# A change to a kernel

A Trainium2 kernel in raw Bass. Each change is traced through the code before it is run; then its result is given, and at the end why.

## The inputs

From the reference program:

~~~python
D_MODEL = 1024
BATCH = 1
SEQ = 1024
DEPTH = 1
CTX_LEN = 256
GRID_W = 64
A_HEADS = 4
A_HEAD_DIM = 128
A_WIDTH = A_HEADS * A_HEAD_DIM
A_CHUNK = 64
B_GROUPS = 4
B_GROUP_DIM = 128
B_WIDTH = B_GROUPS * B_GROUP_DIM
C_GROUPS = 4
C_GROUP_DIM = 128
C_WIDTH = C_GROUPS * C_GROUP_DIM
SGU_CHUNK = 128
ROWS_PER_CHUNK = SGU_CHUNK // GRID_W
N_BRANCH = 3
A_IN = 4 * A_WIDTH
IN_COLS = A_IN + A_WIDTH + B_WIDTH + 2 * C_WIDTH + N_BRANCH * D_MODEL
N_EXPERTS = 16
D_EXPERT = 1024
CAPACITY_FACTOR = 2
EPS = 1e-6
LB_FLOOR = 1e-20
kernel_name = 'hybrid_hgrn2_fourier_sgu_ecmoe_diffusion_block'
_drawn_inputs = setup_inputs
def setup_inputs(seed: int = 0) -> dict:
    key = jax.random.key(seed)
    ks = jax.random.split(key, 18)
    nrm = lambda k, shape, s: jax.random.normal(k, shape, jnp.float32) * s
    return {
        'x': nrm(ks[0], (BATCH, SEQ, D_MODEL), 1.0),
        'c': nrm(ks[1], (BATCH, D_MODEL), 1.0),
        'ctx': nrm(ks[2], (BATCH, CTX_LEN, D_MODEL), 1.0),
        'c_ctx': nrm(ks[3], (D_MODEL,), 1.0),
        'ada_w': nrm(ks[4], (DEPTH, D_MODEL, 6 * D_MODEL), 0.5 * D_MODEL ** -0.5),
        'ada_b': nrm(ks[5], (DEPTH, 6 * D_MODEL), 0.02),
        'norm_w': 1.0 + nrm(ks[6], (DEPTH, 4, D_MODEL), 0.05),
        'w_in': nrm(ks[7], (DEPTH, D_MODEL, IN_COLS), D_MODEL ** -0.5),
        'hgrn_lb_raw': nrm(ks[8], (2, DEPTH, A_WIDTH), 0.5),
        'hgrn_gnorm_w': 1.0 + nrm(ks[9], (DEPTH, A_HEAD_DIM), 0.05),
        'sgu_w': nrm(ks[10], (DEPTH, C_GROUPS, SGU_CHUNK, SGU_CHUNK), SGU_CHUNK ** -0.5),
        'sgu_b': 1.0 + nrm(ks[11], (DEPTH, C_GROUPS, SGU_CHUNK), 0.05),
        'sgu_norm_w': 1.0 + nrm(ks[12], (DEPTH, C_GROUPS, C_GROUP_DIM), 0.05),
        'w_branch': nrm(ks[13], (DEPTH, N_BRANCH, A_WIDTH, D_MODEL), A_WIDTH ** -0.5),
        'w_out': nrm(ks[14], (DEPTH, D_MODEL, D_MODEL), D_MODEL ** -0.5),
        'router_w': nrm(ks[15], (DEPTH, D_MODEL, N_EXPERTS), D_MODEL ** -0.5),
        'exp_w13': nrm(ks[16], (DEPTH, N_EXPERTS, D_MODEL, 2 * D_EXPERT), D_MODEL ** -0.5),
        'exp_w2': nrm(ks[17], (DEPTH, N_EXPERTS, D_EXPERT, D_MODEL), D_EXPERT ** -0.5),
    }
def setup_inputs(seed=0):
    import zlib
    import numpy as np
    out = dict(_drawn_inputs(seed))
    spreads = {}
    factors = {'ctx': 64.0, 'c_ctx': 42.942, 'sgu_b': 2.945, 'sgu_norm_w': 2.947, 'hgrn_gnorm_w': 2.765}
    for name, (base, spread) in spreads.items():
        noise = np.random.default_rng([zlib.crc32(name.encode()), seed]).standard_normal(out[name].shape)
        drawn = base * np.exp(spread * noise) if base else spread * noise
        out[name] = __import__('jax').numpy.asarray(drawn.astype(out[name].dtype))
    for name, factor in factors.items():
        out[name] = (out[name] * factor).astype(out[name].dtype)
    return out
~~~

## The kernel

This version passes the check below. Parts that the changes do not touch are left out, as marked.

~~~python
import math
from contextlib import ExitStack
import numpy as np
import concourse.bass as bass
from concourse import mybir
ALU = mybir.AluOpType
ACT = mybir.ActivationFunctionType
AX = mybir.AxisListType
F32 = mybir.dt.float32
F32R = mybir.dt.float32r
U32 = mybir.dt.uint32
U8 = mybir.dt.uint8
P = 128
D = 1024
T = 1024
TC = 256
H = 4
HD = 128
AW = H * HD
NE = 16
CAP = 2 * T // NE
NK = D // P
NT = T // P
NTC = TC // P
HALF = 512
EPS = 1e-6
# ... lines 27 to 38 stand in the diff
    w = 2 * np.pi / T
    parts = [np.cos(w * ((t * even) % T)), np.sin(w * ((t * even[1:-1]) % T)),
             np.cos(w * ((t * odd) % T)), np.sin(w * ((t * odd) % T))]
# ... lines 42 to 52 left out
        self.banks, self.full, self.sems = banks, full, drained
        self.keys, self.count, self.n = {}, {e: 0 for e in drained}, 0
        self.jobs = []
    def plan(self, key, consumer):
        assert key not in self.keys, key
        self.count[consumer] += 1
        self.keys[key] = self.n
        self.jobs.append((consumer, self.count[consumer]))
        self.n += 1
    def bank(self, key):
        return self.banks[self.keys[key] % len(self.banks)]
# ... lines 64 to 68 left out
    def filled(self, key):
        return self.full, self.keys[key] + 1
    def freed(self, key):
        return self.sems[self.jobs[self.keys[key]][0]]
    def drained(self, key):
        consumer, count = self.jobs[self.keys[key]]
        return self.sems[consumer], count
def schedule():
    steps = [("small",)]
# ... lines 78 to 83 left out
    for h in range(H):
# ... lines 85 to 91 left out
        if h + 1 < H:
            steps += [("prepare", h + 1)]
        steps += [("kv", h), ("out", h)]
# ... lines 95 to 124 stand in the diff
        def sem(name):
            return stack.enter_context(nc.semaphore(name))
        space = -(-nc.sbuf_base // 32) * 32
        sb("fence", [P, 49152])
        AT_H, AT_W, AT_V, AT_OA, AT_A, AT_B = 0, 8192, 20480, 28672, 32768, 40960
# ... lines 130 to 142 stand in the diff
        Gt = r_v[:, NT * AW:].rearrange("p (t n) -> p t n", t=NT)
        oaT = r_oa[:].rearrange("p (h t) -> p h t", h=H)
        U = r_b[:, 7168:8192]
        totals = sb("totals", [P, 2 * NT])
        hb = []
        for r in (r_a, r_b):
            hb.append(dict(X1=r[:, 0:2048].rearrange("p (c a t) -> p c a t", c=NT, a=2),
                           X2=r[:, 2048:4096].rearrange("p (c a t) -> p c a t", c=NT, a=2),
                           F=r[:, 4096:6144],
# ... lines 152 to 156 left out
        zb = r_a[:, 0:4096].rearrange("p (t n) -> p t n", t=NT)
        tdft = r_a[:, 4096:8192].rearrange("p (t n) -> p t n", t=4)
        zfold = [r_b[:, 0:2048].rearrange("p (t n) -> p t n", t=4),
                 r_b[:, 2048:4096].rearrange("p (t n) -> p t n", t=4)]
        AB = r_b[:, 4096:8192].rearrange("p (g e n) -> p g e n", g=4, e=2)
        obT = r_a[:, 0:4096].rearrange("p (g t) -> p g t", g=4)
# ... lines 163 to 175 stand in the diff
        cols = sb("cols", [P, 20])
        gate_add = sb("gate_add", [P, 8])
# ... lines 178 to 180 left out
        csilu = sb("csilu", [P, 2, NK])
# ... lines 182 to 186 left out
        gnorm = sb("gnorm", [P, HD])
# ... lines 188 to 194 left out
        o_sb = sb("o_sb", [P, NT, HD])
# ... lines 196 to 198 left out
        wsraw = o_sb[:, 0:4, :]
        wsT = o_sb[:, 4:8, :]
# ... lines 201 to 212 stand in the diff
        aff = r_b[0:NE, 6144:7168]
        aff2 = r_b[0:NE, 7168:8192]
# ... lines 215 to 235 left out
        banks = [stack.enter_context(nc.psum_tensor(f"bank{i}", [P, 512], F32)) for i in range(8)]
        G = Psum(banks[0:4], sem("g_full"), dict(act=sem("g_drained_act"), dve=sem("g_drained_dve")))
        L = Psum(banks[4:6], sem("l_full"), dict(act=sem("l_drained_act"), dve=sem("l_drained_dve")))
        S2 = Psum(banks[6:8], sem("s_full"), dict(act=sem("s_drained_act"), dve=sem("s_drained_dve")))
        block_jobs = {}
        for st in STEPS:
# ... lines 242 to 266 left out
            elif k in ("dft", "dft2"):
                G.plan(st, "act")
# ... lines 269 to 284 stand in the diff
            elif k == "router":
                G.plan(st + (0,), "dve")
# ... lines 287 to 300 stand in the diff
            before[b] = last_in.get(SLOT[b])
            w_count[b] = w_count.get(before[b], 0) + (48 if b[0] == "z" else 16)
# ... lines 303 to 312 stand in the diff
        x_ready = sem("x_ready")
        kc_ready = sem("kc_ready")
        ctx_done = sem("ctx_done")
        s_ready = sem("s_ready")
        o_ms, o_rs, o_gated, o_ready = (sem(n) for n in ("o_ms", "o_rs", "o_gated", "o_ready"))
        fold_done, vv_done = sem("fold_done"), sem("vv_done")
        v_sq, v_ms, v_rs = sem("v_sq"), sem("v_ms"), sem("v_rs")
# ... lines 320 to 325 stand in the diff
        r_sub, r_exp, r_prob, chosen = (sem(n) for n in ("r_sub", "r_exp", "r_prob", "chosen"))
        vstep, pstep, tick = sem("dve_step"), sem("pool_step"), sem("pool_tick")
        added = sem("added")
# ... lines 329 to 338 left out
        def wcol(b):
            def cut(a, c0, n=HALF):
                return a[:, c0:c0 + n].rearrange("(k p) n -> p k n", p=P)
# ... lines 342 to 357 stand in the diff
            sp.dma_start(small[0:8, :], norm_w[0, 0, :].rearrange("(r n) -> r n", r=8)).then_inc(d_small, 16)
            sp.dma_start(small[8:12, :], sgu_b[0]).then_inc(d_small, 16)
            sp.dma_start(small[12:20, :], hgrn_lb_raw.rearrange("a d (h n) -> (a d h) n", h=H)).then_inc(d_small, 16)
# ... lines 361 to 363 left out
            n_block = [0]
            def load_block():
                i = n_block[0]
                b = BLOCKS[i]
# ... lines 368 to 383 stand in the diff
            load_block()
            for t in range(NTC):
# ... lines 386 to 397 left out
            sp.wait_ge(*S2.filled(("ctx_turn", H - 1)))
            sp.wait_ge(*G.filled(("z", H - 1, "fb", 2)))
# ... lines 400 to 428 stand in the diff
                sp.dma_start(xre[t % 2], x[0, t * P:(t + 1) * P, :]).then_inc(d_xre[t % 2], 16)
                if t >= 1:
# ... lines 431 to 434 left out
            def expert_unit(e, u):
                if u < 8:
                    c0 = (u // 2 % 2) * D + (u // 4) * HALF
                    src, k0 = exp_w13[0, e, :, c0:c0 + HALF], u % 2 * 4
                else:
                    c0 = u % 2 * HALF
                    src, k0 = exp_w2[0, e, :, c0:c0 + HALF], (u - 8) // 2 * 4
# ... lines 442 to 462 left out
        def _(pe):
            def claim(stream, key):
                if stream.reuses(key):
                    pe.wait_ge(*stream.last_drained(key))
                return stream.bank(key)
            def weights(b):
                pe.wait_ge(w_full[SLOT[b]], w_count[b])
                return wslot[SLOT[b]]
            def turn(dst, src, n=P):
                return nc.tensor.transpose(dst, src, ident[0:n, 0:n])
            def tokens_by_cols(bank, w, lhs, t, nk=NK):
                for k in range(nk):
                    mm = nc.tensor.matmul(bank[:], lhs[:, k, t * P:(t + 1) * P], w[:, k, :],
                                          start=(k == 0), stop=(k == nk - 1))
                return mm
            pe.wait_ge(ident_ready, 2)
            for st in STEPS:
# ... lines 480 to 627 left out
                elif kind == "mix":
                    _, g, j = st
# ... lines 630 to 640 left out
                elif kind == "oc_turn":
                    _, g, j = st
                    bank = claim(G, st)
                    pe.wait_ge(*G.drained(("mix", 3, 1)))
                    for t in range(4):
# ... lines 646 to 686 stand in the diff
                    for j in range(2):
                        bank = claim(G, st + (j,))
# ... lines 689 to 771 left out
        @block.scalar
        def _(act):
# ... lines 774 to 779 stand in the diff
            for st in STEPS:
                kind = st[0]
# ... lines 782 to 784 left out
                elif kind == "norm_x":
# ... lines 786 to 788 left out
                    for t in range(nt):
                        nc.scalar.activation(o_sb[:].rearrange("p a b -> p (a b)"), xbuf[g][:, t, :], ACT.Square,
                                             scale=1.0 / math.sqrt(D), accum_out=ss[:, 4 * g + t:4 * g + t + 1]).then_inc(x_ss, 1)
# ... lines 792 to 868 left out
                elif kind == "vv_norm":
                    act.wait_ge(*G.drained(("vv", NT - 1)))
                    for j in range(4):
# ... lines 872 to 874 left out
                        nc.scalar.activation(sq, vg[:, 2 * j:2 * j + 2, :], ACT.Square,
                                             scale=1.0 / math.sqrt(P)).then_inc(vv_sq_ready, 1)
                elif kind == "dft":
                    _, g, par = st
                    bank = take(G, st)
                    nc.scalar.copy(AB[:, g, par, :], bank[:]).then_inc(G.freed(st), 1)
                elif kind == "dft2":
                    _, g, par = st
# ... lines 883 to 887 left out
                elif kind == "mix" and st[1:] == (0, 0):
                    act.wait_ge(ws_t, 1)
                    nc.scalar.copy(wsT, banks[4][:].rearrange("p (c t) -> p c t", c=4)).then_inc(ws_t, 1)
                elif kind == "oc_turn":
# ... lines 892 to 924 stand in the diff
                    t = st[1]
                    bank = take(G, st + (1,))
# ... lines 927 to 990 left out
        def _(dve):
            def take(stream, key):
                dve.wait_ge(*stream.filled(key))
                return stream.bank(key)
            n = [0]
            def step(ins):
# ... lines 997 to 1002 stand in the diff
                if kind == "small":
                    step(nc.vector.tensor_copy(cols[:], take(G, st)[:, 0:20]))
# ... lines 1005 to 1013 left out
                elif kind == "ada_cols":
                    nn = st[1]
# ... lines 1016 to 1129 left out
                elif kind == "dft2":
                    _, g, par = st
# ... lines 1132 to 1141 left out
                elif kind == "mix":
                    _, g, j = st
                    bank = take(G, st)
# ... lines 1145 to 1182 stand in the diff
                    nc.vector.tensor_scalar(ss[:, 16 + t:17 + t], ss[:, t:t + 1], EPS, None, ALU.add).then_inc(y_ms, 1)
                    dve.wait_ge(rows_done, 8)
# ... lines 1185 to 1194 left out
                elif kind == "h2_turn":
                    t = st[1]
                    bank = take(G, st + (0,))
# ... lines 1198 to 1204 stand in the diff
                    dve.sem_inc(G.freed(st + (0,)), 1)
                    dve.sem_inc(r_sub, 1)
# ... lines 1207 to 1275 left out
        def _(pool):
# ... lines 1277 to 1285 left out
            for st in STEPS:
# ... lines 1287 to 1299 left out
                elif kind == "prepare":
                    h = st[1]
                    pool.wait_ge(kc_ready, 2 * (h + 1))
                    for l in range(8):
# ... lines 1304 to 1310 left out
                        ins = nc.gpsimd.tensor_tensor(kb[:, :, 1, :], kb[:, :, 1, :], pair[:, 1, :, 0:1].to_broadcast([P, nb, m]), ALU.mult)
                        if l < 7:
                            ins = nc.gpsimd.tensor_tensor(dst[:, :, 0:nb], pair[:, :, :, 0], pair[:, :, :, 1], ALU.mult)
# ... lines 1314 to 1318 left out
                elif kind == "out":
# ... lines 1320 to 1324 left out
                    pool.wait_ge(*S2.drained(("out", h, 1)))
                    nc.gpsimd.tensor_tensor(o_sb[:], o_sb[:], Gt[:, :, h * HD:(h + 1) * HD], ALU.mult).then_inc(o_gated, 1)
# ... lines 1327 to 1342 stand in the diff
                    pool.wait_ge(x1_ms, t + 1)
                    root(rs[:, 8 + t:9 + t], ss[:, 24 + t:25 + t], 1).then_inc(x1_rs, 1)
# ... lines 1345 to 1401 left out
~~~

## The check

Each version is built for the chip and then run in the instruction-level simulator with its race detector on. The run must end, and the outputs must be finite and agree with the reference within bounds. A version can fail by a data race, a semaphore race, a deadlock, NaN or inf, wrong values, a read of memory that it has not written, or a refusal by the build. The simulator fills memory that was never written with NaN and refuses most reads of bytes that still belong to an earlier tile.

## Change 1, to the kernel above

~~~diff
--- before.py
+++ after.py
@@ -27,12 +27,17 @@
 FLOOR = 1e-20
 LEVELS = 7
 COL = dict(q=0, ff=AW, fb=2 * AW, i=3 * AW, ga=4 * AW, zb=5 * AW, u=6 * AW, v=7 * AW, gate=8 * AW)
-SLOTS = 3
+SLOTS = 2
 BLK = NK * HALF
 UNIT = 4 * HALF
 UNITS = 12
 RAW = 6
 PAIRS = 4
+MERGE = [(b, j) for b in (0, 2, 1) for j in range(NK)]
+PART = 4 * P
+MERGE_UNITS = 3 * len(MERGE)
+RING = 4
+ADA_AT = {8: (0, 1), **{9 + i: (2 + i,) for i in range(14)}}
 def dft_tables():
     t = np.arange(T // 2)[:, None].astype(np.float64)
     even, odd = np.arange(0, T // 2 + 1, 2), np.arange(1, T // 2, 2)
@@ -95,30 +100,35 @@
     steps += [("fold",)]
     steps += [("u", t) for t in range(NT)] + [("o_turn", H - 1)] + [("vv", t) for t in range(NT)]
     steps += [("vv_norm",)]
-    steps += [("dft", g, par) for g in range(4) for par in range(2)]
-    steps += [("dft2", g, par) for g in range(4) for par in range(2)]
+    for g in range(4):
+        for par in range(2):
+            steps += [("dft", g, par), ("h_split", 2 * g + par)]
+    for g in range(4):
+        steps += [("dft2", g, 0), ("dft2", g, 1), ("o_split", 0, g)]
     steps += [("mix", g, j) for g in range(4) for j in range(2)]
     steps += [("oc_turn", g, j) for g in range(4) for j in range(2)]
-    steps += [("merge", b, n, t) for b in (0, 2, 1) for n in range(2) for t in range(NT)]
-    steps += [("ada_rows", n) for n in range(8)]
-    steps += [("merged_turn", j, k) for j in range(2) for k in range(NK)]
+    for q, (b, j) in enumerate(MERGE):
+        if j == 0 and q:
+            steps += [("o_split", b, g) for g in range(4)]
+        if q == len(MERGE) - 1:
+            steps += [("out_split", 0), ("out_split", 1)]
+        steps += [("merge", q)]
+        if q - 1 in ADA_AT and ADA_AT[q - 1][-1] % 2:
+            steps += [("ada_rows", ADA_AT[q - 1][-1] // 2)]
+        steps += [("ada_sum", i) for i in ADA_AT.get(q, ())]
+    steps += [("m_split", 0), ("out_split", 2), ("out_split", 3), ("m_split", 1)]
     for t in range(NT):
-        steps += [("y", t)] + ([("h2_turn", t - 1)] if t else [])
+        steps += [("y", t)] + ([("m_split", t + 2)] if t + 2 < NT else []) + [("y_norm", t)]
+        steps += [("h2_turn", t - 1)] if t else []
     steps += [("h2_turn", NT - 1), ("router",), ("router_turn",), ("choose",), ("choose_turn",)]
     return steps
 def weight_blocks():
     blocks = [("ada_cols", n) for n in range(4)] + [("v",), ("ga",)] + [("z", h) for h in range(H)]
-    blocks += [("zb",), ("u",), ("vv",)]
-    for b in (0, 2, 1):
-        for n in range(2):
-            blocks += [("gate", b, n), ("branch", b, n)]
-    return blocks + [("ada_rows", n) for n in range(8)] + [("out", n) for n in range(2)]
+    return blocks + [("zb",), ("u",), ("vv",)]
 def build(nc, x, c, ctx_in, c_ctx, ada_w, ada_b, norm_w, w_in, hgrn_lb_raw, hgrn_gnorm_w, sgu_w, sgu_b,
           sgu_norm_w, w_branch, w_out, router_w, exp_w13, exp_w2, token_dft, channel_dft, masks_in, out,
           h2_dram, moe_dram):
     STEPS, BLOCKS = schedule(), weight_blocks()
-    merge_steps = [st for st in STEPS if st[0] == "merge"]
-    merge_index = {st: i for i, st in enumerate(merge_steps)}
     with ExitStack() as stack:
         def sb(name, shape, dt=F32):
             return stack.enter_context(nc.sbuf_tensor(name, shape, dt))
@@ -130,13 +140,13 @@
         def place(name, at, n, dt=F32):
             return nc.alloc_sbuf_tensor_at(name, [P, n], dt, offset=space + 4 * at)
         r_h = place("r_h", AT_H, NK * T)
-        r_w = place("r_w", AT_W, SLOTS * BLK)
+        r_w = place("r_w", AT_W, 3 * BLK)
         r_v = place("r_v", AT_V, 2 * NT * AW)
         r_oa = place("r_oa", AT_OA, H * T)
         r_a = place("r_a", AT_A, 8192)
         r_b = place("r_b", AT_B, 8192)
+        r_c = sb("r_c", [P, NK * TC])
         hT = r_h[:].rearrange("p (k t) -> p k t", k=NK)
-        r_c = sb("r_c", [P, NK * TC])
         hcT = r_c[:].rearrange("p (k t) -> p k t", k=NK)
         wslot = [r_w[:, s * BLK:(s + 1) * BLK].rearrange("p (k n) -> p k n", k=NK) for s in range(SLOTS)]
         V = r_v[:, 0:NT * AW].rearrange("p (t n) -> p t n", t=NT)
@@ -163,13 +173,27 @@
         vg = V
         ug = Gt
         ocT = r_a[:, 4096:8192].rearrange("p (g t) -> p g t", g=4)
-        merged = r_b[:].rearrange("p (t n) -> p t n", t=NT)
-        mT = hT
+        mT = r_b[:].rearrange("p (k t) -> p k t", k=NK)
         rows = r_oa[:].rearrange("p (r n) -> p r n", r=4)
         x1 = r_a[:].rearrange("p (t n) -> p t n", t=NT)
-        h2T = r_v[:].rearrange("p (k t) -> p k t", k=NK)
-        ybuf = [r_b[:, 4096 + 1024 * i:5120 + 1024 * i] for i in range(2)]
-        xre = [r_b[:, 6144 + 1024 * i:7168 + 1024 * i] for i in range(2)]
+        h2T = mT
+        ybuf = [r_v[:, 6144 + 1024 * i:7168 + 1024 * i] for i in range(2)]
+        xre = [r_v[:, 4096 + 1024 * i:5120 + 1024 * i] for i in range(2)]
+        h_hi = place("h_hi", AT_W, NK * T, F32R)[:].rearrange("p (k t) -> p k t", k=NK)
+        h_lo = place("h_lo", AT_H, NK * T, F32R)[:].rearrange("p (k t) -> p k t", k=NK)
+        o_hi = place("o_hi", AT_W + 2 * BLK, H * T, F32R)[:].rearrange("p (k t) -> p k t", k=H)
+        o_lo = [place(f"o_lo{b}", at, H * T, F32R)[:].rearrange("p (k t) -> p k t", k=H)
+                for b, at in enumerate((AT_OA, AT_A, AT_A + 4096))]
+        raw_m = [r_v[:, u * PART:(u + 1) * PART].rearrange("p (k n) -> p k n", k=4) for u in range(RING)]
+        wm = place("wm", AT_V + RING * PART, 2 * RING * PART, F32R)
+        wm_hi = [wm[:, 2 * u * PART:(2 * u + 1) * PART].rearrange("p (k n) -> p k n", k=4) for u in range(RING)]
+        wm_lo = [wm[:, (2 * u + 1) * PART:(2 * u + 2) * PART].rearrange("p (k n) -> p k n", k=4) for u in range(RING)]
+        out_raw = [x.rearrange("p (k n) -> p k n", k=4) for x in (
+            r_a[:, 4096:6144], r_a[:, 6144:8192], r_c[:], r_w[:, 2 * BLK:2 * BLK + 2048])]
+        out_hi = place("out_hi", AT_W, 2 * BLK, F32R)[:].rearrange("p (n k c) -> p n k c", n=2, k=NK)
+        out_lo = place("out_lo", AT_H, 2 * BLK, F32R)[:].rearrange("p (n k c) -> p n k c", n=2, k=NK)
+        mt_hi = place("mt_hi", AT_V, 2 * D, F32R)[:].rearrange("p (s k t) -> p s k t", s=2, k=NK)
+        mt_lo = place("mt_lo", AT_V + 2 * D, 2 * D, F32R)[:].rearrange("p (s k t) -> p s k t", s=2, k=NK)
         ident = sb("ident", [P, P])
         half_pow = sb("half_pow", [P, 32])
         small = sb("small", [20, P])
@@ -201,12 +225,13 @@
         pq = [r_c[:, 512 * i:512 * (i + 1)] for i in range(2)]
         snorm = r_c[:, 1024:1536]
         cdft = r_c[:, 1536:1792]
-        sig = [r_v[:, 512 * i:512 * (i + 1)] for i in range(2)]
-        gated = [r_v[:, 1024 + 512 * i:1536 + 512 * i] for i in range(2)]
-        cbig = r_c[:, 0:NK * P].rearrange("p (k m) -> p k m", k=NK)
-        rowb = r_c[:, NK * P:2 * NK * P]
-        roww = r_v[:, 2048:3072]
-        rw = r_c[:, 1024:1152].rearrange("p (k e) -> p k e", e=NE)
+        sig = [r_v[:, 6144 + 512 * i:6656 + 512 * i] for i in range(2)]
+        gated = [r_v[:, 7168 + 512 * i:7680 + 512 * i] for i in range(2)]
+        ada_part = r_c[:].rearrange("p (k n) -> p k n", k=4)
+        flat = o_sb[:].rearrange("p a b -> p (a b)")
+        ada_bias, norm_row = flat[:, 0:HALF], flat[:, HALF:]
+        ones = gnorm
+        rw = gnorm[:].rearrange("p (k e) -> p k e", e=NE)
         prob = r_b[:, 4480:4608].rearrange("p (t e) -> p t e", e=NE)
         pmax = sb("pmax", [P, NT])
         psumm = sb("psumm", [P, NT])
@@ -269,16 +294,13 @@
             elif k in ("mix", "ada_rows"):
                 G.plan(st, "dve")
             elif k == "merge":
-                G.plan(("gate",) + st[1:], "act")
-                G.plan(("branch",) + st[1:], "dve")
-                block_jobs[("gate",) + st[1:3]] = ("gate",) + st[1:]
-                block_jobs[("branch",) + st[1:3]] = ("branch",) + st[1:]
-            elif k == "merged_turn":
-                G.plan(st, "act" if st[2] % 2 else "dve")
+                for j in range(2):
+                    G.plan(("gate",) + st[1:] + (j,), "act")
+                for j in range(2):
+                    G.plan(("branch",) + st[1:] + (j,), "dve")
             elif k == "y":
                 for n in range(2):
                     G.plan(st + (n,), "act")
-                    block_jobs[("out", n)] = st + (n,)
             elif k == "h2_turn":
                 for j in range(2):
                     G.plan(st + (j,), "act" if j else "dve")
@@ -287,14 +309,13 @@
             elif k in ("router_turn", "choose_turn"):
                 for j in range(2):
                     G.plan(st + (j,), "dve")
-            if k in ("ada_cols", "ada_rows"):
+            if k == "ada_cols":
                 block_jobs[st] = st
             elif k in ("v", "ga", "zb", "u", "vv"):
                 block_jobs[(k,)] = st
             elif k == "z":
                 block_jobs[("z", st[1])] = st
-        first3 = BLOCKS.index(("gate", 0, 0))
-        SLOT = {b: i % 2 if i < first3 else (1, 0, 2)[(i - first3) % 3] for i, b in enumerate(BLOCKS)}
+        SLOT = {b: i % SLOTS for i, b in enumerate(BLOCKS)}
         w_full = [sem(f"w_full{s}") for s in range(SLOTS)]
         w_count, last_in, before = {}, {}, {}
         for b in BLOCKS:
@@ -303,10 +324,10 @@
             last_in[SLOT[b]] = b
         d_small, d_mod, d_row, d_late, d_mask, d_tab, d_ws = (sem(n) for n in ("d_small", "d_mod", "d_row", "d_late", "d_mask", "d_tab", "d_ws"))
         d_x = [sem(f"d_x{g}") for g in range(3)]
-        d_rb, d_rw, d_rt, d_xre = sem("d_rb"), sem("d_rw"), sem("d_rt"), [sem("d_xre0"), sem("d_xre1")]
+        d_xre = [sem("d_xre0"), sem("d_xre1")]
         d_h2, d_zero = [sem("d_h2_0"), sem("d_h2_1")], sem("d_zero")
         ident_ready, pow_ready, zero_ready = sem("ident_ready"), sem("pow_ready"), sem("zero_ready")
-        csilu_ready, cbig_ready = sem("csilu_ready"), sem("cbig_ready")
+        csilu_ready = sem("csilu_ready")
         lb_max, lb_ready = sem("lb_max"), sem("lb_ready")
         x_ss, x_ms, x_rs, x_normed = sem("x_ss"), sem("x_ms"), sem("x_rs"), sem("x_normed")
         ga_gated = sem("ga_gated")
@@ -320,6 +341,12 @@
         ws_t, vv_sq_ready, ob_done = sem("ws_t"), sem("vv_sq_ready"), sem("ob_done")
         merged_done = sem("merged_done")
         rows_done = sem("rows_done")
+        h_hi_done, h_lo_done, o_hi_done, o_lo_done = sem("h_hi_done"), sem("h_lo_done"), sem("o_hi_done"), sem("o_lo_done")
+        m_full = [sem(f"m_full{s}") for s in range(RING)]
+        m_hi_done, m_lo_done, m_used = sem("m_hi_done"), sem("m_lo_done"), sem("m_used")
+        d_ada, d_rows, ones_ready, ada_summed, ada_added = (sem(n) for n in ("d_ada", "d_rows", "ones_ready", "ada_summed", "ada_added"))
+        d_out_w = [sem(f"d_out_w{s}") for s in range(4)]
+        out_hi_done, out_lo_done, mt_hi_done, mt_lo_done = (sem(n) for n in ("out_hi_done", "out_lo_done", "mt_hi_done", "mt_lo_done"))
         y_ss, y_ms, y_rs, x1_done, x1_ss, x1_ms, x1_rs, h2_done = (sem(n) for n in (
             "y_ss", "y_ms", "y_rs", "x1_done", "x1_ss", "x1_ms", "x1_rs", "h2_done"))
         yg = sem("yg")
@@ -342,16 +369,19 @@
             k = b[0]
             if k == "ada_cols":
                 return ada_w[0, :, b[1] * HALF:(b[1] + 1) * HALF].rearrange("(p k) n -> p k n", k=NK)
-            if k == "ada_rows":
-                c0 = 2048 + b[1] * HALF
-                return ada_w[0, :, c0:c0 + HALF].rearrange("(p k) n -> p k n", k=NK)
-            if k == "gate":
-                return cut(w_in[0], COL["gate"] + b[1] * D + b[2] * HALF)
-            if k == "branch":
-                return cut(w_branch[0, b[1]], b[2] * HALF)
-            if k == "out":
-                return cut(w_out[0], b[1] * HALF)
             return cut(w_in[0], COL[{"v": "i", "ga": "ga", "zb": "zb", "u": "u", "vv": "v"}[k]])
+        def merge_unit(i):
+            b, j = MERGE[i // 3]
+            if i % 3 < 2:
+                c0, r0 = COL["gate"] + b * D + j * P, i % 3 * HALF
+                src = w_in[0, r0:r0 + HALF, c0:c0 + P]
+            else:
+                src = w_branch[0, b, :, j * P:(j + 1) * P]
+            return src.rearrange("(k p) n -> p k n", p=P)
+        def unit_used(i):
+            if i % 3 == 0:
+                return m_used, i // 3 + 1
+            return G.filled((("gate", "branch")[i % 3 - 1], i // 3, 1))
         block = stack.enter_context(nc.Block())
         @block.sync
         def _(sp):
@@ -368,16 +398,12 @@
                 n_block[0] += 1
                 if before[b]:
                     sp.wait_ge(*G.filled(block_jobs[before[b]]))
-                elif SLOT[b] == 2:
-                    sp.wait_ge(v_sq, 4)
                 w = wslot[SLOT[b]]
                 if b[0] == "z":
                     for j, name in enumerate(("q", "ff", "fb")):
                         c0 = COL[name] + b[1] * HD
                         sp.dma_start(w[:, :, j * HD:(j + 1) * HD],
                                      w_in[0, :, c0:c0 + HD].rearrange("(k p) n -> p k n", p=P)).then_inc(w_full[SLOT[b]], 16)
-                elif b[0] == "branch":
-                    sp.dma_start(w[:, 0:4, :], wcol(b)).then_inc(w_full[SLOT[b]], 16)
                 else:
                     sp.dma_start(w, wcol(b)).then_inc(w_full[SLOT[b]], 16)
             load_block()
@@ -400,29 +426,44 @@
             sp.dma_start(snorm, sgu_norm_w.rearrange("a g n -> a (g n)").to_broadcast([P, 4 * P])).then_inc(d_late, 16)
             sp.dma_start(cdft, channel_dft).then_inc(d_late, 16)
             sp.dma_start(tdft, token_dft.rearrange("(t p) n -> p t n", p=P)).then_inc(d_tab, 16)
-            for _ in range(4):
+            while n_block[0] < len(BLOCKS):
                 load_block()
             sp.wait_ge(o_ready, 4)
             sp.wait_ge(*S2.filled(("o_turn", H - 1, 1)))
             sp.dma_start(wsraw, sgu_w[0].rearrange("g p q -> p g q")).then_inc(d_ws, 16)
-            for n in range(8):
-                while n_block[0] < BLOCKS.index(("ada_rows", n)) + 1:
-                    load_block()
-                seg, j = n // 2, n % 2
-                if j == 0:
-                    if seg == 0:
-                        sp.wait_ge(merged_done, 4 * NT)
-                    else:
-                        sp.wait_ge(rows_done, 2 * seg)
-                    c0 = 2048 + seg * D
-                    sp.dma_start(rowb, ada_b[0:1, c0:c0 + D].to_broadcast([P, D])).then_inc(d_rb, 16)
-                    nw = {0: 1, 1: 1, 2: 2, 3: 3}[seg]
-                    sp.dma_start(roww, norm_w[0, nw:nw + 1, :].to_broadcast([P, D])).then_inc(d_rb, 16)
-            while n_block[0] < len(BLOCKS):
-                load_block()
-            sp.wait_ge(rows_done, 8)
+            sp.wait_ge(*G.filled(("mix", 3, 1)))
+            for i in range(MERGE_UNITS):
+                if i >= RING:
+                    sp.wait_ge(m_lo_done, i - RING + 1)
+                sp.dma_start(raw_m[i % RING], merge_unit(i)).then_inc(m_full[i % RING], 16)
+                if i % 3 == 0:
+                    for part in ADA_AT.get(i // 3 - 1, ()):
+                        if part:
+                            sp.wait_ge(ada_added, part)
+                        else:
+                            sp.wait_ge(ob_done, 8)
+                        n, kh = part // 2, part % 2
+                        c0 = 2048 + n * HALF
+                        src = ada_w[0, :, c0:c0 + HALF].rearrange("(p k) n -> p k n", k=NK)
+                        sp.dma_start(ada_part, src[:, 4 * kh:4 * kh + 4, :]).then_inc(d_ada, 16)
+                        if kh:
+                            if n:
+                                sp.wait_ge(rows_done, n)
+                            nw, r0 = (1, 1, 2, 3)[n // 2], n % 2 * HALF
+                            sp.dma_start(ada_bias, ada_b[0:1, c0:c0 + HALF].to_broadcast([P, HALF])).then_inc(d_rows, 16)
+                            sp.dma_start(norm_row, norm_w[0, nw:nw + 1, r0:r0 + HALF].to_broadcast([P, HALF])).then_inc(d_rows, 16)
+            for u in range(4):
+                if u == 0:
+                    sp.wait_ge(*G.filled(("branch", 2 * NK - 1, 1)))
+                elif u == 2:
+                    sp.wait_ge(ada_added, 16)
+                elif u == 3:
+                    sp.wait_ge(*G.filled(("branch", len(MERGE) - 1, 1)))
+                n, kh = u // 2, u % 2
+                sp.dma_start(out_raw[u], w_out[0, kh * HALF:(kh + 1) * HALF, n * HALF:(n + 1) * HALF].rearrange(
+                    "(k p) n -> p k n", p=P)).then_inc(d_out_w[u], 16)
+            sp.wait_ge(*G.filled(("ada_rows", 7)))
             sp.dma_start(rw, router_w[0].rearrange("(k p) e -> p k e", p=P)).then_inc(d_row, 16)
-            sp.wait_ge(*G.filled(("merged_turn", 1, NK - 1)))
             for t in range(NT):
                 if t >= 2:
                     sp.wait_ge(x1_done, t - 1)
@@ -646,41 +687,51 @@
                         mm = turn(bank[:, t * P:(t + 1) * P], ug[:, 4 * j + t, g * P:(g + 1) * P])
                     mm.then_inc(G.full, 1)
                 elif kind == "merge":
-                    _, b, n, t = st
-                    w = weights(("gate", b, n))
-                    tokens_by_cols(claim(G, ("gate",) + st[1:]), w, hT, t).then_inc(G.full, 1)
-                    w = weights(("branch", b, n))
-                    bank = claim(G, ("branch",) + st[1:])
-                    if n == 0 and t == 0:
-                        if b == 0:
-                            pe.wait_ge(*S2.drained(("o_turn", H - 1, 1)))
-                        elif b == 2:
-                            pe.wait_ge(*G.drained(("oc_turn", 3, 1)))
-                        else:
-                            pe.wait_ge(ob_done, 8)
-                    tokens_by_cols(bank, w, (oaT, obT, ocT)[b], t, 4).then_inc(G.full, 1)
+                    q = st[1]
+                    b = MERGE[q][0]
+                    for part in range(3):
+                        i = 3 * q + part
+                        if i == 0:
+                            pe.wait_ge(h_lo_done, NK)
+                        if part == 2 and MERGE[q][1] == 0:
+                            pe.wait_ge(o_lo_done, 4 * (q // NK + 1))
+                        pe.wait_ge(m_lo_done, i + 1)
+                        for j in range(2):
+                            key = ("branch" if part == 2 else "gate", q, j)
+                            bank = G.bank(key) if part == 1 else claim(G, key)
+                            xh, xl = (h_hi, h_lo) if part < 2 else (o_hi, o_lo[b])
+                            for k in range(4):
+                                kx = 4 * part + k if part < 2 else k
+                                first, last = part != 1 and k == 0, part and k == 3
+                                cut = slice(j * HALF, (j + 1) * HALF)
+                                wh, wl = wm_hi[i % RING][:, k, :], wm_lo[i % RING][:, k, :]
+                                nc.tensor.matmul(bank[:], wh, xh[:, kx, cut], start=first, stop=False)
+                                nc.tensor.matmul(bank[:], wh, xl[:, kx, cut], start=False, stop=False)
+                                mm = nc.tensor.matmul(bank[:], wl, xh[:, kx, cut], start=False, stop=bool(last))
+                            if part:
+                                mm.then_inc(G.full, 1)
+                            elif j:
+                                mm.then_inc(m_used, 1)
                 elif kind == "ada_rows":
-                    w = weights(st)
+                    n = st[1]
                     bank = claim(G, st)
-                    pe.wait_ge(cbig_ready, 1)
-                    for k in range(NK):
-                        mm = nc.tensor.matmul(bank[:], cbig[:, k, :], w[:, k, :], start=(k == 0), stop=(k == NK - 1))
-                    mm.then_inc(G.full, 1)
-                elif kind == "merged_turn":
-                    _, j, k = st
-                    bank = claim(G, st)
-                    pe.wait_ge(merged_done, 4 * NT)
-                    for t in range(4):
-                        mm = turn(bank[:, t * P:(t + 1) * P], merged[:, 4 * j + t, k * P:(k + 1) * P])
-                    mm.then_inc(G.full, 1)
+                    pe.wait_ge(ones_ready, 1)
+                    pe.wait_ge(ada_summed, n + 1)
+                    nc.tensor.matmul(bank[:], ones[:], rows[:, n // 2, n % 2 * HALF:(n % 2 + 1) * HALF],
+                                     start=True, stop=True).then_inc(G.full, 1)
                 elif kind == "y":
                     t = st[1]
-                    if t == 0:
-                        pe.wait_ge(*G.drained(("merged_turn", 1, NK - 1)))
-                        pe.wait_ge(*G.drained(("merged_turn", 1, NK - 2)))
+                    pe.wait_ge(mt_lo_done, t + 1)
                     for n in range(2):
-                        w = weights(("out", n))
-                        tokens_by_cols(claim(G, st + (n,)), w, mT, t).then_inc(G.full, 1)
+                        bank = claim(G, st + (n,))
+                        if t == 0:
+                            pe.wait_ge(out_lo_done, 2 * n + 2)
+                        for k in range(NK):
+                            hi, lo = mt_hi[:, t % 2, k, :], mt_lo[:, t % 2, k, :]
+                            nc.tensor.matmul(bank[:], hi, out_hi[:, n, k, :], start=(k == 0), stop=False)
+                            nc.tensor.matmul(bank[:], hi, out_lo[:, n, k, :], start=False, stop=False)
+                            mm = nc.tensor.matmul(bank[:], lo, out_hi[:, n, k, :], start=False, stop=(k == NK - 1))
+                        mm.then_inc(G.full, 1)
                 elif kind == "h2_turn":
                     t = st[1]
                     pe.wait_ge(h2_done, t + 1)
@@ -774,6 +825,12 @@
             def take(stream, key):
                 act.wait_ge(*stream.filled(key))
                 return stream.bank(key)
+            def split_unit(i):
+                if i < MERGE_UNITS:
+                    act.wait_ge(m_full[i % RING], 16 * (i // RING + 1))
+                    if i >= RING:
+                        act.wait_ge(*unit_used(i - RING))
+                    nc.scalar.copy(wm_hi[i % RING], raw_m[i % RING]).then_inc(m_hi_done, 1)
             act.wait_ge(d_mod, 48)
             for j in range(2):
                 nc.scalar.activation(csilu[:, j, :], craw[:, j, :], ACT.Silu).then_inc(csilu_ready, 1)
@@ -892,33 +949,67 @@
                     _, g, j = st
                     bank = take(G, st)
                     nc.scalar.copy(ocT[:, g, j * HALF:(j + 1) * HALF], bank[:]).then_inc(G.freed(st), 1)
+                elif kind == "h_split":
+                    k = st[1]
+                    if k == 0:
+                        act.wait_ge(*G.filled(("vv", NT - 1)))
+                    nc.scalar.copy(h_hi[:, k, :], hT[:, k, :]).then_inc(h_hi_done, 1)
+                elif kind == "o_split":
+                    _, b, g = st
+                    if b == 0 and g == 0:
+                        act.wait_ge(v_sq, 4)
+                        act.wait_ge(*S2.drained(("o_turn", H - 1, 1)))
+                    elif g == 0:
+                        act.wait_ge(*G.filled(("branch", (NK if b == 2 else 2 * NK) - 1, 1)))
+                        if b == 1:
+                            act.wait_ge(ob_done, 8)
+                        else:
+                            act.wait_ge(*G.drained(("oc_turn", 3, 1)))
+                    nc.scalar.copy(o_hi[:, g, :], (oaT, obT, ocT)[b][:, g, :]).then_inc(o_hi_done, 1)
                 elif kind == "merge":
-                    key = ("gate",) + st[1:]
-                    i = merge_index[st]
-                    bank = take(G, key)
-                    if i >= 2:
-                        act.wait_ge(*G.drained(("branch",) + merge_steps[i - 2][1:]))
-                    nc.scalar.activation(sig[i % 2], bank[:], ACT.Sigmoid).then_inc(G.freed(key), 1)
-                elif kind == "merged_turn" and st[2] % 2:
-                    _, j, k = st
-                    bank = take(G, st)
-                    nc.scalar.copy(mT[:, k, j * HALF:(j + 1) * HALF], bank[:]).then_inc(G.freed(st), 1)
-                elif kind == "y":
+                    q = st[1]
+                    if q == 0:
+                        act.wait_ge(*G.filled(("oc_turn", 3, 1)))
+                        for i in range(4):
+                            split_unit(i)
+                    split_unit(3 * q + 4)
+                    for j in range(2):
+                        key = ("gate", q, j)
+                        bank = take(G, key)
+                        if q:
+                            act.wait_ge(*G.drained(("branch", q - 1, j)))
+                        nc.scalar.activation(sig[j], bank[:], ACT.Sigmoid).then_inc(G.freed(key), 1)
+                    split_unit(3 * q + 5)
+                    split_unit(3 * q + 6)
+                elif kind == "out_split":
+                    u = st[1]
+                    act.wait_ge(d_out_w[u], 16)
+                    if u == 0:
+                        act.wait_ge(*G.filled(("gate", len(MERGE) - 1, 1)))
+                    nc.scalar.copy(out_hi[:, u // 2, u % 2 * 4:u % 2 * 4 + 4, :], out_raw[u]).then_inc(out_hi_done, 1)
+                elif kind == "m_split":
+                    t = st[1]
+                    if t == 0:
+                        act.wait_ge(merged_done, 4 * NK)
+                        act.wait_ge(*G.filled(("branch", len(MERGE) - 1, 1)))
+                    elif t >= 2:
+                        act.wait_ge(*G.filled(("y", t - 2, 1)))
+                    nc.scalar.copy(mt_hi[:, t % 2], mT[:, :, t * P:(t + 1) * P]).then_inc(mt_hi_done, 1)
+                elif kind == "y_norm":
                     t = st[1]
                     for n in range(2):
-                        bank = take(G, st + (n,))
-                        if t == 0 and n == 0:
-                            act.wait_ge(*G.filled(("merged_turn", 1, NK - 1)))
+                        key = ("y", t, n)
+                        bank = take(G, key)
                         if t >= 2 and n == 0:
                             act.wait_ge(d_h2[t % 2], 16 * (t // 2))
                             act.wait_ge(*G.filled(("h2_turn", t - 2, 1)))
-                        nc.scalar.copy(ybuf[t % 2][:, n * HALF:(n + 1) * HALF], bank[:]).then_inc(G.freed(st + (n,)), 1)
-                    act.wait_ge(*G.drained(st + (1,)))
-                    nc.scalar.activation(o_sb[:].rearrange("p a b -> p (a b)"), ybuf[t % 2], ACT.Square, scale=1.0 / math.sqrt(D),
+                        nc.scalar.copy(ybuf[t % 2][:, n * HALF:(n + 1) * HALF], bank[:]).then_inc(G.freed(key), 1)
+                    act.wait_ge(*G.drained(("y", t, 1)))
+                    nc.scalar.activation(flat, ybuf[t % 2], ACT.Square, scale=1.0 / math.sqrt(D),
                                          accum_out=ss[:, t:t + 1]).then_inc(y_ss, 1)
                     act.wait_ge(x1_done, t + 1)
                     act.wait_ge(y_ss, t + 1)
-                    nc.scalar.activation(o_sb[:].rearrange("p a b -> p (a b)"), x1[:, t, :], ACT.Square, scale=1.0 / math.sqrt(D),
+                    nc.scalar.activation(flat, x1[:, t, :], ACT.Square, scale=1.0 / math.sqrt(D),
                                          accum_out=ss[:, 8 + t:9 + t]).then_inc(x1_ss, 1)
                     act.wait_ge(x1_ss, t + 1)
                 elif kind == "h2_turn":
@@ -997,6 +1088,11 @@
                 ins.then_inc(vstep, 1)
                 n[0] += 1
                 dve.wait_ge(vstep, n[0])
+            def split_unit(i):
+                if i < MERGE_UNITS:
+                    dve.wait_ge(m_hi_done, i + 1)
+                    nc.vector.tensor_tensor(wm_lo[i % RING], raw_m[i % RING], wm_hi[i % RING].bitcast(F32),
+                                            ALU.subtract).then_inc(m_lo_done, 1)
             nc.vector.memset(zero, 0.0).then_inc(zero_ready, 1)
             for st in STEPS:
                 kind = st[0]
@@ -1145,38 +1241,72 @@
                     uu = ug[:, 4 * j:4 * j + 4, g * P:(g + 1) * P]
                     nc.vector.scalar_tensor_tensor(uu, bank[:].rearrange("p (t n) -> p t n", t=4), cols[:, 8 + g:9 + g], uu,
                                                    ALU.add, ALU.mult).then_inc(G.freed(st), 1)
+                elif kind == "h_split":
+                    k = st[1]
+                    dve.wait_ge(h_hi_done, k + 1)
+                    nc.vector.tensor_tensor(h_lo[:, k, :], hT[:, k, :], h_hi[:, k, :].bitcast(F32), ALU.subtract).then_inc(h_lo_done, 1)
+                elif kind == "o_split":
+                    _, b, g = st
+                    dve.wait_ge(o_hi_done, 4 * (0, 2, 1)[b] + g + 1)
+                    nc.vector.tensor_tensor(o_lo[b][:, g, :], (oaT, obT, ocT)[b][:, g, :], o_hi[:, g, :].bitcast(F32),
+                                            ALU.subtract).then_inc(o_lo_done, 1)
                 elif kind == "merge":
-                    _, b, nn, t = st
-                    i = merge_index[st]
-                    key = ("branch",) + st[1:]
-                    bank = take(G, key)
-                    dve.wait_ge(*G.drained(("gate",) + st[1:]))
-                    if b == 0:
-                        nc.vector.tensor_tensor(merged[:, t, nn * HALF:(nn + 1) * HALF], bank[:], sig[i % 2], ALU.mult).then_inc(G.freed(key), 1)
-                    else:
-                        if i - 2 >= 2 * NT:
-                            dve.wait_ge(merged_done, i - 1 - 2 * NT)
-                        nc.vector.tensor_tensor(gated[i % 2], bank[:], sig[i % 2], ALU.mult).then_inc(G.freed(key), 1)
+                    q = st[1]
+                    b, jj = MERGE[q]
+                    if q == 0:
+                        for i in range(4):
+                            split_unit(i)
+                    split_unit(3 * q + 4)
+                    split_unit(3 * q + 5)
+                    for j in range(2):
+                        key = ("branch", q, j)
+                        bank = take(G, key)
+                        dve.wait_ge(*G.drained(("gate", q, j)))
+                        if b == 0:
+                            nc.vector.tensor_tensor(mT[:, jj, j * HALF:(j + 1) * HALF], bank[:], sig[j], ALU.mult).then_inc(G.freed(key), 1)
+                        else:
+                            if q > NK:
+                                dve.wait_ge(merged_done, 2 * (q - NK) - 1 + j)
+                            nc.vector.tensor_tensor(gated[j], bank[:], sig[j], ALU.mult).then_inc(G.freed(key), 1)
+                    split_unit(3 * q + 6)
+                elif kind == "ada_sum":
+                    part = st[1]
+                    dve.wait_ge(d_ada, 16 * (part + 1))
+                    acc = rows[:, part // 4, part // 2 % 2 * HALF:(part // 2 % 2 + 1) * HALF]
+                    for k in range(4):
+                        cs = csilu[:, 0, 4 * (part % 2) + k:4 * (part % 2) + k + 1]
+                        if k == 0 and part % 2 == 0:
+                            step(nc.vector.tensor_scalar(acc, ada_part[:, 0, :], cs, None, ALU.mult))
+                        else:
+                            step(nc.vector.scalar_tensor_tensor(acc, ada_part[:, k, :], cs, acc, ALU.mult, ALU.add))
+                    dve.sem_inc(ada_added, 1)
+                    if part % 2:
+                        dve.sem_inc(ada_summed, 1)
                 elif kind == "ada_rows":
                     nn = st[1]
                     seg, j = nn // 2, nn % 2
                     bank = take(G, st)
-                    dve.wait_ge(d_rb, 32 * (seg + 1))
+                    dve.wait_ge(d_rows, 32 * (nn + 1))
                     dst = rows[:, seg, j * HALF:(j + 1) * HALF]
-                    step(nc.vector.tensor_tensor(dst, bank[:], rowb[:, j * HALF:(j + 1) * HALF], ALU.add))
+                    step(nc.vector.tensor_tensor(dst, bank[:], ada_bias, ALU.add))
                     dve.sem_inc(G.freed(st), 1)
-                    w = roww[:, j * HALF:(j + 1) * HALF]
                     if seg == 1:
                         dve.sem_inc(rows_done, 1)
                     elif seg == 2:
-                        nc.vector.scalar_tensor_tensor(dst, dst, 1.0, w, ALU.add, ALU.mult).then_inc(rows_done, 1)
+                        nc.vector.scalar_tensor_tensor(dst, dst, 1.0, norm_row, ALU.add, ALU.mult).then_inc(rows_done, 1)
                     else:
-                        nc.vector.tensor_tensor(dst, dst, w, ALU.mult).then_inc(rows_done, 1)
-                elif kind == "merged_turn" and st[2] % 2 == 0:
-                    _, j, k = st
-                    bank = take(G, st)
-                    nc.vector.tensor_copy(mT[:, k, j * HALF:(j + 1) * HALF], bank[:]).then_inc(G.freed(st), 1)
-                elif kind == "y":
+                        nc.vector.tensor_tensor(dst, dst, norm_row, ALU.mult).then_inc(rows_done, 1)
+                elif kind == "out_split":
+                    u = st[1]
+                    dve.wait_ge(out_hi_done, u + 1)
+                    cut = (slice(None), u // 2, slice(u % 2 * 4, u % 2 * 4 + 4))
+                    nc.vector.tensor_tensor(out_lo[cut], out_raw[u], out_hi[cut].bitcast(F32), ALU.subtract).then_inc(out_lo_done, 1)
+                elif kind == "m_split":
+                    t = st[1]
+                    dve.wait_ge(mt_hi_done, t + 1)
+                    nc.vector.tensor_tensor(mt_lo[:, t % 2], mT[:, :, t * P:(t + 1) * P], mt_hi[:, t % 2].bitcast(F32),
+                                            ALU.subtract).then_inc(mt_lo_done, 1)
+                elif kind == "y_norm":
                     t = st[1]
                     y = ybuf[t % 2]
                     dve.wait_ge(y_ss, t + 1)
@@ -1198,7 +1328,6 @@
                     nc.vector.tensor_copy(h2T[:, 0:4, t * P:(t + 1) * P], bank[:].rearrange("p (k t) -> p k t", k=4)).then_inc(G.freed(st + (0,)), 1)
                 elif kind == "router":
                     bank = take(G, st + (0,))
-                    dve.wait_ge(d_h2[0], 8 * NT)
                     logits = bank[:, 0:NT * NE].rearrange("p (t e) -> p t e", e=NE)
                     step(nc.vector.tensor_reduce(pmax[:], logits, AX.X, ALU.max))
                     step(nc.vector.tensor_tensor(prob, logits, pmax[:].rearrange("p (t o) -> p t o", o=1).to_broadcast([P, NT, NE]), ALU.subtract))
@@ -1327,16 +1456,15 @@
                 elif kind == "vv_norm":
                     pool.wait_ge(v_ms, 1)
                     root(rs[:, 0:32], ss[:, 0:32], 32).then_inc(v_rs, 1)
-                elif kind == "merge" and st[1] != 0:
-                    _, b, nn, t = st
-                    i = merge_index[st]
-                    pool.wait_ge(*G.drained(("branch",) + st[1:]))
-                    mm = merged[:, t, nn * HALF:(nn + 1) * HALF]
-                    nc.gpsimd.tensor_tensor(mm, mm, gated[i % 2], ALU.add).then_inc(merged_done, 1)
-                elif kind == "ada_rows" and st[1] == 0:
-                    pool.wait_ge(ob_done, 8)
-                    nc.gpsimd.tensor_copy(cbig, csilu[:, 0, :].rearrange("p (k o) -> p k o", o=1).to_broadcast([P, NK, P])).then_inc(cbig_ready, 1)
-                elif kind == "y":
+                elif kind == "merge" and st[1] >= NK:
+                    q = st[1]
+                    for j in range(2):
+                        pool.wait_ge(*G.drained(("branch", q, j)))
+                        mm = mT[:, MERGE[q][1], j * HALF:(j + 1) * HALF]
+                        nc.gpsimd.tensor_tensor(mm, mm, gated[j], ALU.add).then_inc(merged_done, 1)
+                elif kind == "mix" and st[1:] == (0, 0):
+                    nc.gpsimd.memset(ones[:], 1.0).then_inc(ones_ready, 1)
+                elif kind == "y_norm":
                     t = st[1]
                     pool.wait_ge(y_ms, t + 1)
                     root(rs[:, t:t + 1], ss[:, 16 + t:17 + t], 1).then_inc(y_rs, 1)
~~~

### Trace

**Step 1. The hunks in order.**
- Constants: `SLOTS` 3→2; adds `MERGE` (24 pairs), `PART`=512, `MERGE_UNITS`=72, `RING`=4 and `ADA_AT`.
- Schedule: h/o/out/m splits, `("merge", q)`, `ada_sum`, `y_norm`. `weight_blocks` stops at `vv`, giving 13 blocks.
- Layout: `mT` and `h2T` in `r_b`; `ybuf`, `xre`, `raw_m`, `wm` and `mt_*` in `r_v`; `h_hi` and `out_hi` in `r_w`; `h_lo` and `out_lo` in `r_h`; `o_hi` in the third slot; `o_lo` in place.
- Small buffers: `sig`, `gated`, `ada_part` (`r_c`), `ada_bias` and `norm_row` (`o_sb`), `ones` and `rw` (`gnorm`).
- PSUM plan: two gate and two branch keys per q.
- Semaphores: `m_full`, `m_hi_done`, `m_lo_done`, `m_used`, `d_ada`, `ada_added` and others; `d_rb` and `cbig_ready` go.
- SP: ring loads with ada loads mixed in, then the `w_out` loads.
- PE, Activation, Vector, Pool: the matching bodies. Vector drops the `d_h2` wait in `router`.

**Step 2. Slots and h_split.** Blocks take `i % 2`, so `r_w[0:8192]` holds both slots. `h_hi` overwrites them. Is `vv` still reading? Activation runs `act.wait_ge(*G.filled(("vv", NT - 1)))` at k=0, and MATMULs complete in program order, so the weight reads are over. `h_lo` lies over `hT`, behind `h_hi_done`, hence also behind `vv`. Closed.

**Step 3. o_split.** `o_hi` is 4096 words at `AT_W + 2 * BLK`, ending exactly at `AT_V`. The removed slot-2 wait `v_sq, 4` reappears in `o_split` for b=0. `o_lo[b]` is written elementwise over its own source, after `o_hi_done`. The order 0, 2, 1 matches `4 * (0, 2, 1)[b] + g + 1`. For b=2, Activation waits for branch (7,1), the last read of the earlier `o_hi`. Closed.

**Step 4. r_v during merge.** `raw_m` is 0..2048, `wm` 2048..6144, `sig` 6144..7168, `gated` 7168..8192. SP waits for `mix` (3,1) before writing over `vg`. Activation waits for `oc_turn` (3,1) before `wm` and `sig` go over `ug`. These lines close the entry into the region.

**Step 5. Operands and PSUM.** Both operands of each new split matmul are F32R, at 128×128 by 128×512. One output is 512 fp32, a single bank, as the Trainium skill's PSUM page requires. Pool's new instructions touch only `mT`, `gated` and `ones`, all in SBUF. The gate group starts in part 0 and stops in part 1, in a bank of its own; `G.bank(key)` in part 1 avoids a second claim. `G.full` rises gate 0, gate 1, branch 0, branch 1, the plan order.

**Step 6. The ring's first trips.** SP issues units 0..3 freely, then unit i waits `m_lo_done >= i-3`. At q=0 Activation and Vector split 0..3, then 4, 5 and 6. Activation's split 4 needs `unit_used(0)` = `m_used >= 1`, which PE gives after part 0 of q=0 with unit 0 split. Split 5 needs gate (0,1); split 6 needs branch (0,1). Vector does 4 and 5 before taking the branch bank, then 6. PE needs units 0..2 for q=0, which are among the first four. No cycle here.

General rule from this: Vector's `merge` at q finishes only after `split_unit(3 * q + 6)`, so it needs units up to 3q+6 loaded. A middle trip, q=4, needs 16, 17 and 18; SP has no ada loads there and proceeds.

**Step 7. The ada loads on SP, first trip.** `ADA_AT[8]` is `(0, 1)`. SP reaches it when `i // 3 - 1` is 8 and `i % 3 == 0`, so at i=27. SP first issues unit 27 (slot 3). Then it handles part 0: `sp.wait_ge(ob_done, 8)`, then the load into `ada_part`. Then part 1: `sp.wait_ge(ada_added, part)` with part=1. Who raises `ada_added` to 1?

Only Vector's `dve.sem_inc(ada_added, 1)` in `ada_sum` 0. The schedule appends `("merge", 8)` and, after it, `("ada_sum", 0)` and `("ada_sum", 1)`. Vector therefore finishes its whole `merge` body for q=8 first.

**Step 8. Can Vector finish merge 8 meanwhile?** Its body opens with `split_unit(28)`: `dve.wait_ge(m_hi_done, 29)`. The 29th increment comes from Activation's `split_unit(28)`, also in its q=8 body, which runs `act.wait_ge(m_full[0], 16 * 8)`, that is 128. Slot 0 gets units 0, 4, 8, 12, 16, 20, 24: seven loads, 112. The eighth is unit 28, issued by SP only at i=28. SP is parked at i=27 on `ada_added >= 1`.

The cycle: SP waits for `ada_sum` 0; Vector waits for `m_hi_done` 29; Activation waits for `m_full[0]` 128; that load stands behind SP's wait. Each engine's instruction stream is in order, so none passes its wait. Could another line feed `m_hi_done` or `ada_added`? The printed code has only those increments, and both names are new in this diff, so left-out unchanged lines cannot raise them.

**Step 9. Is the stop reached on every run?** Unit 27 needs `m_lo_done >= 24`, and Vector's q=7 body splits up to 27 in turn. If SP is slow or fast, the wait on `ada_added` still precedes unit 28 in SP order. Timing does not help. The later entries would not trip: at i=30, part 2 waits for `ada_added` 2, which needs units up to 30, and unit 30 is issued just before. Only the doubled entry, two parts with one `ada_part` buffer, blocks.

**Step 10. Remaining places, briefly.**
- `mt_hi` over `raw_m`, `xre` and `mt_lo` over `wm`: guarded by `G.filled` of branch (23,1).
- `ybuf` over `sig` and `gated`: guarded by `merged_done` 32 (16 q's times 2).
- `h2T` over `mT`: token tile t is split before `y` t, and `h2_turn` t comes later.
- `prob` inside `h2T`: written after the router bank is filled, so PE's reads are over.
- `ones` over `gnorm`: the last readers of `gnorm` stand in left-out lines, so the order of this memset is not settled here.
- `flat` over `norm_row` at `y_norm` 0: the way there passes through Vector's later `mt_lo_done`; whether that covers the `rows_done` 8 instruction is not traced here. This is a possible weakness only, and beyond the stop at merge 8.

**Step 11. Weighing.** The cycle of step 8 is certain on every schedule and is met at merge 8. The `gnorm` question is earlier but rests on unseen lines, and the `flat` one lies after the stop. No illegal operand was found. The forecast is a deadlock: SP on `ada_added`, Vector on `m_hi_done`, Activation on `m_full[0]`, with PE then starved of unit 28 as well.

Verdict before the run: it deadlocks (chance of passing: 3 in 100).

### Result

The version deadlocked.

~~~text
DeadlockException: Deadlock detected!
simulate(): machine quiescent with 54 timeline(s) still parked — deadlock:
  core 0 I-196: parked on SemWait { wait: SyncWait { sync_type: semaphore, id: 170, ant_name: Some("ada_added"), wait_mode: sem_ge_imm, wait_value: Some(1), wait_reg: None }, receive_overhead_ns: 0 }
  core 0 I-3245: parked on SemWait { wait: SyncWait { sync_type: semaphore, id: 101, ant_name: Some("g_drained_act"), wait_mode: sem_ge_imm, wait_value: Some(127), wait_reg: None }, receive_overhead_ns: 29 }
~~~

## Trying a fix

Steps 7 and 8 found it: the message's `ada_added` with `wait_value` 1 is SP's wait for part 1, set off by `8: (0, 1)`. The second line's `g_drained_act` 127 names no engine; 52 timelines are unprinted. Part 0 must be loaded and summed one merge earlier.

~~~diff
--- before.py
+++ after.py
@@ -38,5 +38,5 @@
 MERGE_UNITS = 3 * len(MERGE)
 RING = 4
-ADA_AT = {8: (0, 1), **{9 + i: (2 + i,) for i in range(14)}}
+ADA_AT = {7 + i: (i,) for i in range(16)}
 def dft_tables():
     t = np.arange(T // 2)[:, None].astype(np.float64)
~~~

Part p now belongs to merge 7+p. SP's wait for `ada_added` p stands after unit 24+3p, the last unit that merge 6+p needs, so `ada_sum` p-1 is reachable. `ada_sum` 0 now writes `rows` over `o_lo[0]` right after merge 7, but Vector has by then taken branch (7,1), the last read there. The later parts keep their places. The main risk is a race or aliasing fault beyond merge 8, in code never yet run. Chance of passing: 73 in 100.

The patched version passed the check.

The patch cures the fault: `ada_sum` 0 follows merge 7, within units already issued. It keeps the whole change, giving up only one merge between the last `o_lo[0]` read and the first `rows` write. The patched version was not run on a chip. "Part 0 must be loaded and summed one merge earlier" overstates: loading part 1 after unit 30 would also free merge 8. No other printed place needs mending for this deadlock.

## Why change 1 failed

The rule comes from the code: a load issued after a wait in one engine's stream cannot help to satisfy that wait. Before the change, SP loaded each `gate` and `branch` block before its first wait for the ada rows, `merged_done`, so no merge load stood behind it.

A chip would hang too (not run): the hang page of the Trainium skill lists unsatisfiable semaphore waits as a cause.

The trace in hindsight. Steps 7 and 8 decided it, and their counts hold. A detail of step 11 is false: "with PE then starved of unit 28 as well". PE at q=9 first needs unit 27, `m_lo_done` 28, which merge 7 supplies; it then stops, before it asks for unit 28, likely at the claim of gate (9, 0), whose bank Activation has not drained at q=8.

The patched version keeps the `ones` memset and the `flat` over `norm_row` lines of step 10, so neither doubt fails the simulator; that settles nothing about the chip. The `gnorm` doubt rested on left-out lines.

To carry over. When a queue of loads gains a wait, work out which later loads of that same queue the awaited consumer needs first. Give special attention to a schedule entry that places two loads of a single buffer in one visit.
